# Batched matrix product with a bias and a residual added

A Trainium2 kernel in Tile, and a series of changes to it. Each change is traced through the code, then its result is given.

The kernel computes x @ weight + bias + residual over 8192 rows, in eight groups of eight 128-row subtiles. SP issues every load and store in the sequence of `ORDER`, into and out of slots of the buffer `data`, the bias alone going to `bias_rows`. ACT casts each half group of x to BF16 in `xb`, DVE transposes it in 32 by 32 blocks, and both place the result in one half of `xt`; PE multiplies it with `w_sb` into `po`. DVE adds the residual in its slot of `data`, Pool adds the bias there, and SP stores the slot. Counting semaphores order all of this, and inside the engine loops the `Rising` registers hold the count to wait for.

## The reference

~~~python
import numpy as np
def setup_inputs():
    batch, m, k, n = 16, 512, 1024, 768
    return {
        "x": np.random.randn(batch, m, k).astype(np.float32),
        "weight": np.random.randn(k, n).astype(np.float32),
        "bias": np.random.randn(n).astype(np.float32),
        "residual": np.random.randn(batch, m, n).astype(np.float32),
    }
def reference(x: np.ndarray, weight: np.ndarray, bias: np.ndarray,
              residual: np.ndarray) -> np.ndarray:
    return (np.matmul(x, weight) + bias + residual).astype(np.float32)
import numpy as _np_drawn
_drawn = setup_inputs
def setup_inputs():
    _np_drawn.random.seed(127224572)
    return _drawn()
~~~

## The kernel

This version passes the check below.

~~~python
from contextlib import ExitStack
import concourse.bass as bass
import concourse.tile as tile
from concourse import mybir
from concourse._compat import with_exitstack
FP32 = mybir.dt.float32
BF16 = mybir.dt.bfloat16
U32 = mybir.dt.uint32
P = 128
Q = 32
G = 8
B = 4
ORDER = ("x0a w0 w1 bias x0b r0 x1a x1b r1 x2a x2b r2 x3a x3b r3 x4a x4b st0 st1 r4 x5a x5b r5 "
         "st2 x6a x6b r6 x7a x7b r7 st3 st4+ st6 st7a st7b st7c ").split()
PARTS = {"": (0, 8), "a": (0, 4), "b": (4, 8)}
LAST_PARTS = {"a": (0, 4), "b": (4, 6), "c": (6, 8)}
@with_exitstack
def kernel_body(
    ctx: ExitStack,
    tc: tile.TileContext,
    x: bass.AP,
    weight: bass.AP,
    bias: bass.AP,
    residual: bass.AP,
    out: bass.AP,
):
    nc = tc.nc
    stored = ctx.enter_context(nc.semaphore("st"))
    late = 16 * sum(name[:2] == "st" and int(name[2]) > 2 for name in ORDER)
    nc.scalar.sem_inc(stored, late)
    with tc.tile_critical(name="all", no_gpsimd_drain=True):
        emit(nc, ctx, x, weight, bias, residual, out, stored, late)
    nc.sync.wait_ge(stored, late)
def emit(nc, es, x, weight, bias, residual, out, stored, late):
    x2d = x.flatten_outer_dims()
    res2d = residual.flatten_outer_dims()
    out2d = out.flatten_outer_dims()
    M, K = x2d.shape
    N = weight.shape[1]
    R = K // P
    KH = K // 2
    n_sub = M // P
    n_grp = n_sub // G
    n_bat = n_sub // B
    chunks = [(0, 512), (512, N - 512)]
    sp, act, dve, pool, pe = nc.sync, nc.scalar, nc.vector, nc.gpsimd, nc.tensor
    def sbuf(name, shape, dtype):
        return es.enter_context(nc.sbuf_tensor(name, shape, dtype))
    R_SLOT, X_SLOT = G * N, G * K
    X1, X0 = 4 * R_SLOT, 4 * R_SLOT + X_SLOT
    data = sbuf("data", [P, X0 + X_SLOT], FP32)
    w_sb = sbuf("w_sb", [P, R, N], BF16)
    bias_rows = sbuf("bias_rows", [P, N], FP32)
    bias_bc = sbuf("bias_bc", [P, N], FP32)
    xb = sbuf("xb", [P, 2, B, R // 2, 2 * Q, 2], BF16)
    tq = sbuf("tq", [P, B, R // 2, 2, Q], U32)
    xt = sbuf("xt", [P, 2, B, R // 2, P], U32)
    po = es.enter_context(nc.psum_tensor("po", [P, 4, 1024], FP32))
    sems = {"st": stored}
    def sem(name):
        if name not in sems:
            sems[name] = es.enter_context(nc.semaphore(name))
        return sems[name]
    def wait(eng, name, value):
        eng.wait_ge(sem(name), value)
    class Rising:
        def __init__(self, eng, name, first, step):
            self.eng, self.name, self.step = eng, name, step
            self.reg = eng.alloc_register(f"r_{name}")
            eng.reg_mov(self.reg, first)
        def wait(self):
            self.eng.wait_ge(sem(self.name), self.reg)
            self.eng.reg_add(self.reg, self.reg, self.step)
    EV0, TM0 = 2, 1
    def group(ap, g):
        return ap[g * G * P:(g + 1) * G * P, :].rearrange("(p j) k -> p j k", p=P)
    def span(start, size):
        return data[:, start:start + size] if isinstance(start, int) else data[:, bass.ds(start, size)]
    def x_half(g, half):
        return span(X0 - (g % 2) * X_SLOT + half * (B * K), B * K).rearrange("p (t k) -> p t k", k=K)
    def r_home(g):
        return (g % 4) * R_SLOT + ((g + 1) // n_grp) * (X0 - 3 * R_SLOT)
    def r_rows(start, j, n):
        return span(start + j * N, n * N).rearrange("p (j n) -> p j n", n=N)
    w_stage = span(3 * R_SLOT, R * N).rearrange("p (r n) -> p r n", n=N)
    w_rows = weight.rearrange("(p r) n -> p r n", p=P)
    def xb_words(c):
        return xb[:, c].rearrange("p t j a r -> p (t j a r)").bitcast(U32).rearrange(
            "p (t j q a) -> p t j q a", t=B, j=R // 2, q=2)
    def cast_x(g, half, c):
        part = x_half(g, half)[:, :, c * KH:(c + 1) * KH]
        act.copy(out=xb[:, c],
                 in_=part.rearrange("p t (a j r) -> p t j a r", j=R // 2, r=2)).then_inc(sem("cast"), 1)
    def move_blocks(half, q):
        for m in range(P // Q):
            act.copy(out=xt[q * Q:(q + 1) * Q, half, :, :, m * Q:(m + 1) * Q],
                     in_=tq[m * Q:(m + 1) * Q, :, :, q]).then_inc(sem("mv"), 1)
    act.sem_inc(stored, -late)
    xa, xo = Rising(act, "xa", 16, 16), Rising(act, "xb", 16, 16)
    tm, tqs = Rising(act, "tm", 1, 1), Rising(act, "tq", 1, 1)
    with act.Fori(0, n_grp) as g:
        for half, loaded in ((0, xa), (1, xo)):
            loaded.wait()
            cast_x(g, half, 0)
            tm.wait()
            cast_x(g, half, 1)
            tqs.wait()
            for q in (0, 1):
                move_blocks(half, q)
    def transpose_blocks():
        dve.transpose(out=tq[:], in_=xb_words(0)).then_inc(sem("tq"), 1)
    def transpose_and_move(half):
        for q in (2, 3):
            words = xb_words(1)[:, :, :, q % 2]
            for m in range(P // Q):
                ins = dve.transpose(out=xt[q * Q:(q + 1) * Q, half, :, :, m * Q:(m + 1) * Q],
                                    in_=words[m * Q:(m + 1) * Q])
        ins.then_inc(sem("tm"), 1)
    def evacuate(home, j, n):
        rt = r_rows(home, j, n)
        dve.tensor_add(out=rt, in0=po[:, j % 4:j % 4 + n, :N], in1=rt).then_inc(sem("ev"), 1)
    dve.memset(bias_rows[:], 0.0).then_inc(sem("ev"), EV0)
    dve.sem_inc(sem("tm"), TM0)
    wait(dve, "bias", 16)
    dve.stream_shuffle(out=bias_bc[:], in_=bias_rows[:], mask=[0] * 32).then_inc(sem("bb"), 1)
    cast, pt, res = Rising(dve, "cast", 1, 1), Rising(dve, "pt", 2, 2), Rising(dve, "r", 16, 16)
    with dve.Fori(0, n_grp) as g:
        for half in (0, 1):
            cast.wait()
            transpose_blocks()
            cast.wait()
            transpose_and_move(half)
            if half == 0:
                with dve.If(g > 0):
                    home = r_home(g - 1)
                    for j in (4, 6):
                        pt.wait()
                        evacuate(home, j, 2)
            else:
                res.wait()
                home = r_home(g)
                for j in (0, 2):
                    pt.wait()
                    evacuate(home, j, 2)
    last = r_home(n_grp - 1)
    wait(dve, "pt", n_sub - 2)
    evacuate(last, 4, 2)
    wait(dve, "add", 29)
    for j in (6, 7):
        wait(dve, "pt", n_sub - G + 1 + j)
        evacuate(last, j, 1)
    ev_end = EV0 + n_sub // 2 + 1
    for h in (0, 1):
        part = slice(h * (R // 2), (h + 1) * (R // 2))
        wait(pool, f"w{h}", 16)
        pool.tensor_copy(out=w_sb[:, part, :], in_=w_stage[:, part, :]).then_inc(sem("wc"), 1)
    wait(pool, "bb", 1)
    def add_bias(t):
        rt = r_rows(r_home(t // G), t % G, 2)
        pool.tensor_add(out=rt, in0=rt,
                        in1=bias_bc[:, None, :].to_broadcast((P, 2, N))).then_inc(sem("add"), 1)
    adds = 0
    added = {}
    for t in range(0, n_sub - 2, 2):
        wait(pool, "ev", EV0 + t // 2 + 1)
        add_bias(t)
        adds += 1
        added[t + 1] = adds
        if t == n_sub - G - 2:
            wait(pool, "r", 16 * n_grp)
            add_bias(n_sub - 2)
            adds += 1
            assert adds == 29
    landed = {}
    def load_into(name):
        before = landed.get(name, 0)
        landed[name] = before + 16
        if before:
            wait(sp, name, before)
        return name
    for name in ORDER:
        into = name
        if name == "bias":
            wait(sp, "ev", EV0)
            src, dst = bias[None, :].to_broadcast((P // Q, N)), bias_rows[0:P:Q, :]
        elif name[0] == "w":
            k0 = int(name[1]) * (R // 2)
            src, dst = w_rows[:, k0:k0 + R // 2, :], w_stage[:, k0:k0 + R // 2, :]
        elif name[0] == "x":
            g, part = int(name[1]), name[2:]
            j0, j1 = PARTS[part]
            if g > 1 and part == "a":
                wait(sp, "cast", 2 * (2 * g - 2))
            if g == 3 and part == "a":
                wait(sp, "wc", 2)
            into = load_into(name[0] + part)
            src, dst = group(x2d, g)[:, j0:j1, :], x_half(g, j0 // B)
        elif name[0] == "r":
            g = int(name[1])
            if g == n_grp - 1:
                wait(sp, "cast", 2 * (2 * g))
            elif g > 3:
                wait(sp, f"st{g - 4}", 16)
            into = load_into("r")
            src, dst = group(res2d, g), r_rows(r_home(g), 0, G)
        else:
            g, part = int(name[2]), name[3:]
            n = 2 if part == "+" else 1
            j0, j1 = (LAST_PARTS if g == n_grp - 1 else PARTS)[part.strip("+")]
            end = (g + n - 1) * G + j1
            if end == n_sub:
                wait(sp, "ev", ev_end)
            else:
                wait(sp, "add", added[end - 1])
            src, dst = r_rows(r_home(g), j0, j1 - j0), group(out2d, g)[:, j0:j1, :]
            if n > 1:
                src = span(r_home(g), n * R_SLOT).rearrange("p (g k) -> p g k", g=n)
                dst = out2d[g * G * P:(g + n) * G * P, :].rearrange(
                    "(g p j) n -> p g (j n)", g=n, p=P)
            if g > 2:
                into = "st"
        sp.dma_start(out=dst, in_=src).then_inc(sem(into), 16)
    wait(pe, "wc", 2)
    mv, tm, ev = Rising(pe, "mv", 8, 8), Rising(pe, "tm", TM0 + 1, 1), Rising(pe, "ev", 1, 1)
    with pe.Fori(0, n_bat) as b:
        mv.wait()
        tm.wait()
        for i in range(B):
            if i % 2 == 0:
                ev.wait()
            words = xt[:, bass.ds(b % 2, 1), i].rearrange("p o j m -> p (o j) m").bitcast(
                BF16).rearrange("p j (m r) -> p j r m", r=2)
            for k in range(R):
                lhsT = words[:, k // 2, k % 2, :]
                for c, (n0, nl) in enumerate(chunks):
                    dst, rhs = po[:, i, n0:n0 + nl], w_sb[:, k, n0:n0 + nl]
                    if c == 0:
                        ins = pe.matmul(dst, lhsT=lhsT, rhs=rhs, start=(k == 0), stop=(k == R - 1))
                    else:
                        ins = pe.add_instruction(mybir.InstMatmult(
                            name=nc.get_next_instruction_name(),
                            ins=[pe.lower_ap(rhs), pe.lower_ap(lhsT, for_matmul_weights=True)],
                            outs=[pe.lower_ap(dst)],
                            start_tensor_calc=(k == 0),
                            stop_tensor_calc=(k == R - 1),
                            tile_size=(P, P), tile_position=(0, 0), ldweights=False))
            ins.then_inc(sem("pt"), 1)
_INS = ['x', 'weight', 'bias', 'residual']
_OUTS = [((16, 512, 768), 'float32')]
def kernel(**inputs):
    import numpy as _np
    import concourse.bacc as _bacc
    import concourse.tile as _tile
    from concourse import mybir as _mybir
    from concourse.bass_utils import run_bass_kernel_spmd as _run
    nc = _bacc.Bacc("TRN2", target_bir_lowering=False, num_devices=1)
    arrays, args = {}, []
    for name in _INS:
        a = _np.ascontiguousarray(inputs[name])
        if a.dtype.kind in "iu":
            a = a.astype(_np.int64)
        arrays[f"in_{name}_dram"] = a
        args.append(nc.dram_tensor(f"in_{name}_dram", a.shape, _mybir.dt.from_np(a.dtype), kind="ExternalInput").ap())
    for i, (shape, dtype) in enumerate(_OUTS):
        dt = _mybir.dt.from_np(_np.dtype(dtype))
        args.append(nc.dram_tensor(f"out_{i}_dram", shape, dt, kind="ExternalOutput").ap())
    with _tile.TileContext(nc) as tc:
        kernel_body(tc, *args)
    r = _run(nc, [arrays], core_ids=[0])
    got = tuple(r.results[0][f"out_{i}_dram"] for i in range(len(_OUTS)))
    return got[0]
~~~

## The check

Each version is built for the chip and then run in the instruction-level simulator with its race detector on. The run must end, and the outputs must be finite and agree with the reference within bounds. A version can fail by a data race (a PSUM bank conflict among them), a semaphore race, a deadlock, NaN or inf, wrong values, a read of memory that it has not written, or a refusal by the build. The simulator fills memory that was never written with NaN and refuses most reads of bytes that still belong to an earlier tile. Tile gives a tile its slot at its first write; tiles of one tag take their slots in the order in which the code first writes them, while other ready work may be reordered; a deadlock over slots is found when the kernel is built.

## Change 1, to the kernel above

~~~diff
--- before.py
+++ after.py
@@ -200,7 +200,7 @@
             if g == n_grp - 1:
                 wait(sp, "cast", 2 * (2 * g))
             elif g > 3:
-                wait(sp, f"st{g - 4}", 16)
+                wait(sp, f"st{(g - 4) // 2 * 2}", 16)
             into = load_into("r")
             src, dst = group(res2d, g), r_rows(r_home(g), 0, G)
         else:
~~~

The change makes the residual loads of groups 4 and 5 both wait for `st0`, while group 6 still waits for `st2`. Two things are to be checked: whether the store `st1` has finished reading its slot of `data` before `r5` writes that slot, and whether `r4` and `r6` each wait for the store of the slot that `r_home` gives them.

`st1` reads slot 1 of `data`, and `r_home(5)` gives `r5` that slot. Before `r5`, SP waits for `st0` at 16 and, in `load_into`, for `r` at 80, which `r4` completes. `r4` follows `st1` on SP's queue; both have 128 partitions outermost and use the same sixteen engines. The Trainium skill's page "DMA: Bandwidth & Descriptors" says that a completed descriptor shows an earlier one of its queue to have finished reading, but not writing. The read of slot 1 is over.

`r4` takes slot 0 and names `st0`; `r6` takes slot 2 and `(6 - 4) // 2 * 2` names `st2`. Both match.

The store `st1` raises its own semaphore, because `into = "st"` needs `g > 2`, and `r5` now waits on `st0` in its place. `nc.sync.wait_ge(stored, late)` counts 96 from the six stores of groups 3 to 7. Group 1's rows are unconfirmed at the program's end, which the build refuses. On a chip, later strongly ordered increments on those engines would land after these writes.

Verdict: the build refuses it.

Result: the version was refused by the build.

~~~text
stores: the program may end before its outputs are written: each DMA to an output signals a semaphore, and the program waits for its last value: ['out_0_dram']
~~~

## Change 2, to the kernel above

This one passes the check and is taken as given; a later change starts from it.

~~~diff
--- before.py
+++ after.py
@@ -220,31 +220,32 @@
             if g > 2:
                 into = "st"
         sp.dma_start(out=dst, in_=src).then_inc(sem(into), 16)
+    pe.addr_align(256, offset=0, max_nops=0)
     wait(pe, "wc", 2)
     mv, tm, ev = Rising(pe, "mv", 8, 8), Rising(pe, "tm", TM0 + 1, 1), Rising(pe, "ev", 1, 1)
-    with pe.Fori(0, n_bat) as b:
-        mv.wait()
-        tm.wait()
-        for i in range(B):
-            if i % 2 == 0:
-                ev.wait()
-            words = xt[:, bass.ds(b % 2, 1), i].rearrange("p o j m -> p (o j) m").bitcast(
-                BF16).rearrange("p j (m r) -> p j r m", r=2)
-            for k in range(R):
-                lhsT = words[:, k // 2, k % 2, :]
-                for c, (n0, nl) in enumerate(chunks):
-                    dst, rhs = po[:, i, n0:n0 + nl], w_sb[:, k, n0:n0 + nl]
-                    if c == 0:
-                        ins = pe.matmul(dst, lhsT=lhsT, rhs=rhs, start=(k == 0), stop=(k == R - 1))
-                    else:
-                        ins = pe.add_instruction(mybir.InstMatmult(
-                            name=nc.get_next_instruction_name(),
-                            ins=[pe.lower_ap(rhs), pe.lower_ap(lhsT, for_matmul_weights=True)],
-                            outs=[pe.lower_ap(dst)],
-                            start_tensor_calc=(k == 0),
-                            stop_tensor_calc=(k == R - 1),
-                            tile_size=(P, P), tile_position=(0, 0), ldweights=False))
-            ins.then_inc(sem("pt"), 1)
+    with pe.Fori(0, n_grp):
+        for half in (0, 1):
+            mv.wait()
+            tm.wait()
+            for i in range(B):
+                if i % 2 == 0:
+                    ev.wait()
+                words = xt[:, half, i].bitcast(BF16).rearrange("p j (m r) -> p j r m", r=2)
+                for k in range(R):
+                    lhsT = words[:, k // 2, k % 2, :]
+                    for c, (n0, nl) in enumerate(chunks):
+                        dst, rhs = po[:, i, n0:n0 + nl], w_sb[:, k, n0:n0 + nl]
+                        if c == 0:
+                            ins = pe.matmul(dst, lhsT=lhsT, rhs=rhs, start=(k == 0), stop=(k == R - 1))
+                        else:
+                            ins = pe.add_instruction(mybir.InstMatmult(
+                                name=nc.get_next_instruction_name(),
+                                ins=[pe.lower_ap(rhs), pe.lower_ap(lhsT, for_matmul_weights=True)],
+                                outs=[pe.lower_ap(dst)],
+                                start_tensor_calc=(k == 0),
+                                stop_tensor_calc=(k == R - 1),
+                                tile_size=(P, P), tile_position=(0, 0), ldweights=False))
+                ins.then_inc(sem("pt"), 1)
 _INS = ['x', 'weight', 'bias', 'residual']
 _OUTS = [((16, 512, 768), 'float32')]
 def kernel(**inputs):
~~~

## Change 3, to the kernel above

~~~diff
--- before.py
+++ after.py
@@ -152,7 +152,7 @@
     ev_end = EV0 + n_sub // 2 + 1
     for h in (0, 1):
         part = slice(h * (R // 2), (h + 1) * (R // 2))
-        wait(pool, f"w{h}", 16)
+        wait(pool, "w", 16)
         pool.tensor_copy(out=w_sb[:, part, :], in_=w_stage[:, part, :]).then_inc(sem("wc"), 1)
     wait(pool, "bb", 1)
     def add_bias(t):
@@ -184,8 +184,7 @@
             wait(sp, "ev", EV0)
             src, dst = bias[None, :].to_broadcast((P // Q, N)), bias_rows[0:P:Q, :]
         elif name[0] == "w":
-            k0 = int(name[1]) * (R // 2)
-            src, dst = w_rows[:, k0:k0 + R // 2, :], w_stage[:, k0:k0 + R // 2, :]
+            src, dst = w_rows, w_stage
         elif name[0] == "x":
             g, part = int(name[1]), name[2:]
             j0, j1 = PARTS[part]
~~~

The change makes each weight load move all of `w_rows` into `w_stage` and has both pool copies wait on a semaphore `w`. Two things are to be checked: whether some DMA that `ORDER` issues raises `w` to 16, and whether every write of `w_stage` is ordered against other writes of it and against the pool's reads.

Pool waits with `wait(pool, "w", 16)`. On SP, `into = name` makes the two weight loads raise `w0` and `w1`, each to 16. The semaphore `w` stays at 0, so Pool stops before its first copy and `wc` never rises.

Both loads now have `src, dst = w_rows, w_stage`, which is words 18432 to 24575 of `data` on all partitions. `w1` follows `w0` directly in `ORDER`, and the `w` branch holds no wait, so SP issues the second write without having waited for `w0`. Sharing SP's queue does not help: the Trainium skill's page "DMA: Bandwidth & Descriptors" says that an earlier DMA may still be writing when a later one on its engine completes. The two writes race.

The race is met first, since both loads stand near the head of SP's list, while Pool's stop shows only when every engine has run dry. The two writes carry equal bytes, so a chip would suffer from the stop at `w` and not from the overlap.

Verdict: it fails with a data race.

Result: the version failed with a data race.

~~~text
RaceCondition: Single-core race (core 0)
WRITE(data) without proper synchronization with prior op WRITE(data) that updates w0 to 16, but this WRITE only waited on w0 >= 0. Both are SDMA packets (numbered per (queue, engine) ring, over the whole run, in the order their producers registered them): prior is packets on HWDGE queue of SP (qSPDynamicHW) engines 0,1,2,3,4,5,6,7,8,9,10,11,12,13,14,15 (#1 on engine 0); current is packets on HWDGE queue of SP (qSPDynamicHW) engines 0,1,2,3,4,5,6,7,8,9,10,11,12,13,14,15 (#2 on engine 0): same ring (engine 0), but no packet from #1 up to (not including) #2 carries DMB or WB, and a bit on the lat [cut]
[cut]
~~~

## Change 4, on top of change 2

~~~diff
--- before.py
+++ after.py
@@ -10,6 +10,9 @@
 Q = 32
 G = 8
 B = 4
+K, N = 1024, 768
+R_SLOT, X_SLOT = G * N, G * K
+DATA = 4 * R_SLOT + 2 * X_SLOT
 ORDER = ("x0a w0 w1 bias x0b r0 x1a x1b r1 x2a x2b r2 x3a x3b r3 x4a x4b st0 st1 r4 x5a x5b r5 "
          "st2 x6a x6b r6 x7a x7b r7 st3 st4+ st6 st7a st7b st7c ").split()
 PARTS = {"": (0, 8), "a": (0, 4), "b": (4, 8)}
@@ -28,15 +31,22 @@
     stored = ctx.enter_context(nc.semaphore("st"))
     late = 16 * sum(name[:2] == "st" and int(name[2]) > 2 for name in ORDER)
     nc.scalar.sem_inc(stored, late)
+    data = ctx.enter_context(nc.sbuf_tensor("data", [P, DATA], FP32))
+    at = nc._sbuf_addr_for_side(None) - 4 * DATA
+    head = nc.alloc_sbuf_tensor_at("head", [P, B * K], FP32, offset=at + 4 * (DATA - X_SLOT))
+    first = ctx.enter_context(nc.semaphore("xa"))
+    rows = x.flatten_outer_dims()[:G * P, :].rearrange("(p j) k -> p j k", p=P)[:, :B, :]
+    ins = nc.sync.dma_start(out=head[:].rearrange("p (j k) -> p j k", k=K),
+                            in_=rows).then_inc(first, 16)
+    tc.no_tile_sem_insts.add(ins.ins.name)
     with tc.tile_critical(name="all", no_gpsimd_drain=True):
-        emit(nc, ctx, x, weight, bias, residual, out, stored, late)
-    nc.sync.wait_ge(stored, late)
-def emit(nc, es, x, weight, bias, residual, out, stored, late):
+        emit(nc, ctx, x, weight, bias, residual, out, data, first, stored, late)
+    tc.keep_in_program_order(nc.sync.wait_ge(stored, late))
+def emit(nc, es, x, weight, bias, residual, out, data, first, stored, late):
     x2d = x.flatten_outer_dims()
     res2d = residual.flatten_outer_dims()
     out2d = out.flatten_outer_dims()
-    M, K = x2d.shape
-    N = weight.shape[1]
+    M = x2d.shape[0]
     R = K // P
     KH = K // 2
     n_sub = M // P
@@ -46,9 +56,7 @@
     sp, act, dve, pool, pe = nc.sync, nc.scalar, nc.vector, nc.gpsimd, nc.tensor
     def sbuf(name, shape, dtype):
         return es.enter_context(nc.sbuf_tensor(name, shape, dtype))
-    R_SLOT, X_SLOT = G * N, G * K
-    X1, X0 = 4 * R_SLOT, 4 * R_SLOT + X_SLOT
-    data = sbuf("data", [P, X0 + X_SLOT], FP32)
+    X0 = DATA - X_SLOT
     w_sb = sbuf("w_sb", [P, R, N], BF16)
     bias_rows = sbuf("bias_rows", [P, N], FP32)
     bias_bc = sbuf("bias_bc", [P, N], FP32)
@@ -56,7 +64,7 @@
     tq = sbuf("tq", [P, B, R // 2, 2, Q], U32)
     xt = sbuf("xt", [P, 2, B, R // 2, P], U32)
     po = es.enter_context(nc.psum_tensor("po", [P, 4, 1024], FP32))
-    sems = {"st": stored}
+    sems = {"st": stored, "xa": first}
     def sem(name):
         if name not in sems:
             sems[name] = es.enter_context(nc.semaphore(name))
@@ -171,14 +179,14 @@
             add_bias(n_sub - 2)
             adds += 1
             assert adds == 29
-    landed = {}
+    landed = {"xa": 16}
     def load_into(name):
         before = landed.get(name, 0)
         landed[name] = before + 16
         if before:
             wait(sp, name, before)
         return name
-    for name in ORDER:
+    for name in ORDER[1:]:
         into = name
         if name == "bias":
             wait(sp, "ev", EV0)
@@ -220,7 +228,6 @@
             if g > 2:
                 into = "st"
         sp.dma_start(out=dst, in_=src).then_inc(sem(into), 16)
-    pe.addr_align(256, offset=0, max_nops=0)
     wait(pe, "wc", 2)
     mv, tm, ev = Rising(pe, "mv", 8, 8), Rising(pe, "tm", TM0 + 1, 1), Rising(pe, "ev", 1, 1)
     with pe.Fori(0, n_grp):
~~~

The change issues the first `x` load before the critical section through a tensor `head` placed by address over `data`, and drops `pe.addr_align`. Two things are to be checked: whether `head` covers exactly the bytes that `x_half(0, 0)` reads, and whether the early DMA's count on `xa` orders that write before ACT's first cast, with `landed` and `ORDER[1:]` agreeing.

`DATA` is 4 * 6144 + 2 * 8192 = 40960 words. With `at` as the start of `data`, `head` begins `4 * (DATA - X_SLOT)` bytes in, at word 32768, and holds `B * K` = 4096 words per partition. `x_half(0, 0)` spans 4096 words from `X0 = DATA - X_SLOT`, which is also word 32768. The two ranges coincide.

The early DMA raises `first`, entered in `sems` as `xa`, to 16. ACT's first `xa` wait is for 16, ahead of `cast_x(g, half, 0)`. `landed = {"xa": 16}` makes `x1a` wait for that count, and `ORDER[1:]` leaves `x0a` out, so the counts agree.

What is left is the tensor that owns the bytes. The DMA writes them as `head`, which has its own allocation over part of `data`; ACT's first cast reads them as `data`. The simulator refuses most reads of bytes that belong to another tile, this cast's among them, so this cast is refused although its wait is met. On a chip both names are one address, and the cast would read the loaded rows.

Verdict: it reads memory that it has not written, or goes out of bounds.

Result: the version read memory that it had not written, or went out of bounds.

~~~text
RuntimeError: Attempt to read data for sbuf tensor data (id: 6) accessed memory that's potentially conflicting with
  - head_56 (line 36, id: 7)
~~~

## Change 5, to the kernel above

This one passes the check and is taken as given; some later changes start from it.

~~~diff
--- before.py
+++ after.py
@@ -10,8 +10,8 @@
 Q = 32
 G = 8
 B = 4
-ORDER = ("x0a w0 w1 bias x0b r0 x1a x1b r1 x2a x2b r2 x3a x3b r3 x4a x4b st0 st1 r4 x5a x5b r5 "
-         "st2 x6a x6b r6 x7a x7b r7 st3 st4+ st6 st7a st7b st7c ").split()
+ORDER = ("x0a w0 bias w1 x0b r0 x1a x1b r1 x2 r2 x3 r3 x4 st0 st1 "
+         "r4 x5 r5 st2 x6a x6b r6 x7a x7b r7 st3 st4+ st6 st7a st7b st7c").split()
 PARTS = {"": (0, 8), "a": (0, 4), "b": (4, 8)}
 LAST_PARTS = {"a": (0, 4), "b": (4, 6), "c": (6, 8)}
 @with_exitstack
@@ -53,6 +53,7 @@
     bias_rows = sbuf("bias_rows", [P, N], FP32)
     bias_bc = sbuf("bias_bc", [P, N], FP32)
     xb = sbuf("xb", [P, 2, B, R // 2, 2 * Q, 2], BF16)
+    warm = sbuf("warm", [P, 1], FP32)
     tq = sbuf("tq", [P, B, R // 2, 2, Q], U32)
     xt = sbuf("xt", [P, 2, B, R // 2, P], U32)
     po = es.enter_context(nc.psum_tensor("po", [P, 4, 1024], FP32))
@@ -76,8 +77,8 @@
         return ap[g * G * P:(g + 1) * G * P, :].rearrange("(p j) k -> p j k", p=P)
     def span(start, size):
         return data[:, start:start + size] if isinstance(start, int) else data[:, bass.ds(start, size)]
-    def x_half(g, half):
-        return span(X0 - (g % 2) * X_SLOT + half * (B * K), B * K).rearrange("p (t k) -> p t k", k=K)
+    def x_rows(g, j, n):
+        return span(X0 - (g % 2) * X_SLOT + j * K, n * K).rearrange("p (t k) -> p t k", k=K)
     def r_home(g):
         return (g % 4) * R_SLOT + ((g + 1) // n_grp) * (X0 - 3 * R_SLOT)
     def r_rows(start, j, n):
@@ -88,7 +89,7 @@
         return xb[:, c].rearrange("p t j a r -> p (t j a r)").bitcast(U32).rearrange(
             "p (t j q a) -> p t j q a", t=B, j=R // 2, q=2)
     def cast_x(g, half, c):
-        part = x_half(g, half)[:, :, c * KH:(c + 1) * KH]
+        part = x_rows(g, half * B, B)[:, :, c * KH:(c + 1) * KH]
         act.copy(out=xb[:, c],
                  in_=part.rearrange("p t (a j r) -> p t j a r", j=R // 2, r=2)).then_inc(sem("cast"), 1)
     def move_blocks(half, q):
@@ -96,6 +97,7 @@
             act.copy(out=xt[q * Q:(q + 1) * Q, half, :, :, m * Q:(m + 1) * Q],
                      in_=tq[m * Q:(m + 1) * Q, :, :, q]).then_inc(sem("mv"), 1)
     act.sem_inc(stored, -late)
+    act.copy(out=warm[:], in_=nc.const_aps.tensor(0.0, [P, 1], FP32))
     xa, xo = Rising(act, "xa", 16, 16), Rising(act, "xb", 16, 16)
     tm, tqs = Rising(act, "tm", 1, 1), Rising(act, "tq", 1, 1)
     with act.Fori(0, n_grp) as g:
@@ -189,12 +191,15 @@
         elif name[0] == "x":
             g, part = int(name[1]), name[2:]
             j0, j1 = PARTS[part]
-            if g > 1 and part == "a":
+            if g > 1 and part != "b":
                 wait(sp, "cast", 2 * (2 * g - 2))
-            if g == 3 and part == "a":
+            if g == 3:
                 wait(sp, "wc", 2)
-            into = load_into(name[0] + part)
-            src, dst = group(x2d, g)[:, j0:j1, :], x_half(g, j0 // B)
+                whole = 16 * sum(n[0] == "x" and len(n) == 2 for n in ORDER)
+                sp.sem_inc(sem("xb"), whole)
+                landed["xb"] += whole
+            into = load_into("xb" if part == "b" else "xa")
+            src, dst = group(x2d, g)[:, j0:j1, :], x_rows(g, j0, j1 - j0)
         elif name[0] == "r":
             g = int(name[1])
             if g == n_grp - 1:
~~~

## Change 6, on top of change 5

~~~diff
--- before.py
+++ after.py
@@ -10,7 +10,7 @@
 Q = 32
 G = 8
 B = 4
-ORDER = ("x0a w0 bias w1 x0b r0 x1a x1b r1 x2 r2 x3 r3 x4 st0 st1 "
+ORDER = ("x0a w0 bias w1 x0b r0 x1a x1b r1 x2 r2 x3 r3 x4 st0+ "
          "r4 x5 r5 st2 x6a x6b r6 x7a x7b r7 st3 st4+ st6 st7a st7b st7c").split()
 PARTS = {"": (0, 8), "a": (0, 4), "b": (4, 8)}
 LAST_PARTS = {"a": (0, 4), "b": (4, 6), "c": (6, 8)}
@@ -74,7 +74,7 @@
             self.eng.reg_add(self.reg, self.reg, self.step)
     EV0, TM0 = 2, 1
     def group(ap, g):
-        return ap[g * G * P:(g + 1) * G * P, :].rearrange("(p j) k -> p j k", p=P)
+        return ap.rearrange("(p g j) k -> p g j k", p=P, j=G)[:, g]
     def span(start, size):
         return data[:, start:start + size] if isinstance(start, int) else data[:, bass.ds(start, size)]
     def x_rows(g, j, n):
@@ -97,7 +97,6 @@
             act.copy(out=xt[q * Q:(q + 1) * Q, half, :, :, m * Q:(m + 1) * Q],
                      in_=tq[m * Q:(m + 1) * Q, :, :, q]).then_inc(sem("mv"), 1)
     act.sem_inc(stored, -late)
-    act.copy(out=warm[:], in_=nc.const_aps.tensor(0.0, [P, 1], FP32))
     xa, xo = Rising(act, "xa", 16, 16), Rising(act, "xb", 16, 16)
     tm, tqs = Rising(act, "tm", 1, 1), Rising(act, "tq", 1, 1)
     with act.Fori(0, n_grp) as g:
@@ -181,7 +180,7 @@
             wait(sp, name, before)
         return name
     for name in ORDER:
-        into = name
+        into = name.rstrip("+")
         if name == "bias":
             wait(sp, "ev", EV0)
             src, dst = bias[None, :].to_broadcast((P // Q, N)), bias_rows[0:P:Q, :]
@@ -205,7 +204,7 @@
             if g == n_grp - 1:
                 wait(sp, "cast", 2 * (2 * g))
             elif g > 3:
-                wait(sp, f"st{g - 4}", 16)
+                wait(sp, f"st{(g - 4) // 2 * 2}", 16)
             into = load_into("r")
             src, dst = group(res2d, g), r_rows(r_home(g), 0, G)
         else:
@@ -220,8 +219,7 @@
             src, dst = r_rows(r_home(g), j0, j1 - j0), group(out2d, g)[:, j0:j1, :]
             if n > 1:
                 src = span(r_home(g), n * R_SLOT).rearrange("p (g k) -> p g k", g=n)
-                dst = out2d[g * G * P:(g + n) * G * P, :].rearrange(
-                    "(g p j) n -> p g (j n)", g=n, p=P)
+                dst = out2d.rearrange("(p g j) n -> p g (j n)", p=P, j=G)[:, g:g + n]
             if g > 2:
                 into = "st"
         sp.dma_start(out=dst, in_=src).then_inc(sem(into), 16)
~~~

The change assigns rows to groups by `(p g j)`, merges `st0` and `st1` into `st0+` counted on `st0`, and drops the copy into `warm`. Two things are to be checked: whether `x`, `residual` and `out` all use the same row mapping, fused stores included, and whether `r4`, `r5` and `r6` each wait on a semaphore raised by the store that read their slot.

`group` maps partition p, group g and subtile j to row 64 * p + 8 * g + j. The loads of `x` and `residual` and the one-group stores go through it. Two-group stores take `out2d.rearrange("(p g j) n -> p g (j n)", p=P, j=G)[:, g:g + n]`, the same row formula with j and n merged into 6144 words. `st0+` reads slots 0 and 1 of `data`, which hold groups 0 and 1, and `st4+` reads those slots for groups 4 and 5. All three tensors agree.

`name.rstrip("+")` makes `st0+` raise `st0`, after `add` reaches `added[15]` = 8, the adds of both groups. Those need `ev` at 10, which DVE reaches in half 0 of group 2, whose `x2` stands before `st0+` on SP. `r4` and `r5` write slots 0 and 1, and `(g - 4) // 2 * 2` is 0 for both, so they wait for `st0`; `r6` writes slot 2 and waits for `st2`. The six later stores bring `st` to 96. The dropped copy wrote only `warm`.

Verdict: it passes the check.

Result: the version passed the check.

## Change 7, on top of change 5

This one passes the check and is taken as given; a later change starts from it.

~~~diff
--- before.py
+++ after.py
@@ -225,31 +225,42 @@
             if g > 2:
                 into = "st"
         sp.dma_start(out=dst, in_=src).then_inc(sem(into), 16)
+    half_bytes = B * (R // 2) * P * 4
+    xt_end = nc.lookup_mloc(xt).addr + (P - 1) * 4
+    step = pe.alloc_register("step")
+    pe.reg_mov(step, half_bytes)
+    at = {}
+    for i in range(B):
+        for k in range(R):
+            at[i, k] = pe.alloc_register(f"at_{i}_{k}")
+            pe.reg_add(at[i, k], pe.zero_reg, xt_end + (i * (R // 2) + k // 2) * P * 4 + k % 2 * 2)
+    def stationary(i, k):
+        name = at[i, k].name
+        return mybir.RegisterAccessPattern(
+            ap=[[half_bytes, P], [2, P]], dtype=BF16, memsetref="xt_set", regref=name,
+            is_regloc_offset=False, reg_ap_offset=name, const_ap_offset=0, const_sub_tensor_id=0)
     wait(pe, "wc", 2)
     mv, tm, ev = Rising(pe, "mv", 8, 8), Rising(pe, "tm", TM0 + 1, 1), Rising(pe, "ev", 1, 1)
-    with pe.Fori(0, n_bat) as b:
+    with pe.Fori(0, n_bat):
         mv.wait()
         tm.wait()
         for i in range(B):
             if i % 2 == 0:
                 ev.wait()
-            words = xt[:, bass.ds(b % 2, 1), i].rearrange("p o j m -> p (o j) m").bitcast(
-                BF16).rearrange("p j (m r) -> p j r m", r=2)
             for k in range(R):
-                lhsT = words[:, k // 2, k % 2, :]
                 for c, (n0, nl) in enumerate(chunks):
-                    dst, rhs = po[:, i, n0:n0 + nl], w_sb[:, k, n0:n0 + nl]
-                    if c == 0:
-                        ins = pe.matmul(dst, lhsT=lhsT, rhs=rhs, start=(k == 0), stop=(k == R - 1))
-                    else:
-                        ins = pe.add_instruction(mybir.InstMatmult(
-                            name=nc.get_next_instruction_name(),
-                            ins=[pe.lower_ap(rhs), pe.lower_ap(lhsT, for_matmul_weights=True)],
-                            outs=[pe.lower_ap(dst)],
-                            start_tensor_calc=(k == 0),
-                            stop_tensor_calc=(k == R - 1),
-                            tile_size=(P, P), tile_position=(0, 0), ldweights=False))
+                    ins = pe.add_instruction(mybir.InstMatmult(
+                        name=nc.get_next_instruction_name(),
+                        ins=[pe.lower_ap(w_sb[:, k, n0:n0 + nl]), stationary(i, k)],
+                        outs=[pe.lower_ap(po[:, i, n0:n0 + nl])],
+                        start_tensor_calc=(k == 0),
+                        stop_tensor_calc=(k == R - 1),
+                        tile_size=(P, P), tile_position=(0, 0),
+                        ldweights=None if c == 0 else False))
             ins.then_inc(sem("pt"), 1)
+        for reg in at.values():
+            pe.reg_add(reg, reg, step)
+        pe.reg_sub(step, pe.zero_reg, step)
 _INS = ['x', 'weight', 'bias', 'residual']
 _OUTS = [((16, 512, 768), 'float32')]
 def kernel(**inputs):
~~~

## Change 8, on top of change 7

~~~diff
--- before.py
+++ after.py
@@ -10,8 +10,8 @@
 Q = 32
 G = 8
 B = 4
-ORDER = ("x0a w0 bias w1 x0b r0 x1a x1b r1 x2 r2 x3 r3 x4 st0 st1 "
-         "r4 x5 r5 st2 x6a x6b r6 x7a x7b r7 st3 st4+ st6 st7a st7b st7c").split()
+ORDER = ("x0a w0 w1 bias x0b r0 x1a x1b r1 x2a x2b r2 x3a x3b r3 x4a x4b st0 st1 r4 x5a x5b r5 "
+         "st2 x6a x6b r6 x7a x7b r7 st3 st4+ st6 st7a st7b st7c ").split()
 PARTS = {"": (0, 8), "a": (0, 4), "b": (4, 8)}
 LAST_PARTS = {"a": (0, 4), "b": (4, 6), "c": (6, 8)}
 @with_exitstack
@@ -53,7 +53,6 @@
     bias_rows = sbuf("bias_rows", [P, N], FP32)
     bias_bc = sbuf("bias_bc", [P, N], FP32)
     xb = sbuf("xb", [P, 2, B, R // 2, 2 * Q, 2], BF16)
-    warm = sbuf("warm", [P, 1], FP32)
     tq = sbuf("tq", [P, B, R // 2, 2, Q], U32)
     xt = sbuf("xt", [P, 2, B, R // 2, P], U32)
     po = es.enter_context(nc.psum_tensor("po", [P, 4, 1024], FP32))
@@ -77,8 +76,8 @@
         return ap[g * G * P:(g + 1) * G * P, :].rearrange("(p j) k -> p j k", p=P)
     def span(start, size):
         return data[:, start:start + size] if isinstance(start, int) else data[:, bass.ds(start, size)]
-    def x_rows(g, j, n):
-        return span(X0 - (g % 2) * X_SLOT + j * K, n * K).rearrange("p (t k) -> p t k", k=K)
+    def x_half(g, half):
+        return span(X0 - (g % 2) * X_SLOT + half * (B * K), B * K).rearrange("p (t k) -> p t k", k=K)
     def r_home(g):
         return (g % 4) * R_SLOT + ((g + 1) // n_grp) * (X0 - 3 * R_SLOT)
     def r_rows(start, j, n):
@@ -89,7 +88,7 @@
         return xb[:, c].rearrange("p t j a r -> p (t j a r)").bitcast(U32).rearrange(
             "p (t j q a) -> p t j q a", t=B, j=R // 2, q=2)
     def cast_x(g, half, c):
-        part = x_rows(g, half * B, B)[:, :, c * KH:(c + 1) * KH]
+        part = x_half(g, half)[:, :, c * KH:(c + 1) * KH]
         act.copy(out=xb[:, c],
                  in_=part.rearrange("p t (a j r) -> p t j a r", j=R // 2, r=2)).then_inc(sem("cast"), 1)
     def move_blocks(half, q):
@@ -97,7 +96,6 @@
             act.copy(out=xt[q * Q:(q + 1) * Q, half, :, :, m * Q:(m + 1) * Q],
                      in_=tq[m * Q:(m + 1) * Q, :, :, q]).then_inc(sem("mv"), 1)
     act.sem_inc(stored, -late)
-    act.copy(out=warm[:], in_=nc.const_aps.tensor(0.0, [P, 1], FP32))
     xa, xo = Rising(act, "xa", 16, 16), Rising(act, "xb", 16, 16)
     tm, tqs = Rising(act, "tm", 1, 1), Rising(act, "tq", 1, 1)
     with act.Fori(0, n_grp) as g:
@@ -191,15 +189,12 @@
         elif name[0] == "x":
             g, part = int(name[1]), name[2:]
             j0, j1 = PARTS[part]
-            if g > 1 and part != "b":
+            if g > 1 and part == "a":
                 wait(sp, "cast", 2 * (2 * g - 2))
-            if g == 3:
+            if g == 3 and part == "a":
                 wait(sp, "wc", 2)
-                whole = 16 * sum(n[0] == "x" and len(n) == 2 for n in ORDER)
-                sp.sem_inc(sem("xb"), whole)
-                landed["xb"] += whole
-            into = load_into("xb" if part == "b" else "xa")
-            src, dst = group(x2d, g)[:, j0:j1, :], x_rows(g, j0, j1 - j0)
+            into = load_into(name[0] + part)
+            src, dst = group(x2d, g)[:, j0:j1, :], x_half(g, j0 // B)
         elif name[0] == "r":
             g = int(name[1])
             if g == n_grp - 1:
~~~

The change returns `ORDER` and the `x` loads to half-group form and removes `warm`, keeping the register-addressed stationary operand. Two things are to be checked: whether the `xa` and `xb` counts match ACT's `Rising` waits with no `sp.sem_inc`, and whether `xt_end` and the `at` registers still address `xt` once the SBUF layout has shifted.

Each `x{g}a` adds 16 to `xa` and each `x{g}b` adds 16 to `xb`, through `load_into(name[0] + part)`. ACT's two `Rising` waits start at 16 and step by 16, once per group, so wait g + 1 on each is met by that group's own half, and both end at 128. `load_into` holds the next load on a semaphore until the last has landed. Slot reuse waits at part `a`, for `cast` at 4 * (g - 1), and part `b` follows it on SP.

`xt_end = nc.lookup_mloc(xt).addr + (P - 1) * 4` takes the address that `xt` has in this build, so the 32 `at` registers move with it when `warm` leaves the layout. Their offsets, `(i * (R // 2) + k // 2) * P * 4 + k % 2 * 2`, depend only on the shape of `xt`, which is the same as in the version it starts from. `half_bytes` is 4 * 4 * 128 * 4 = 8192, one half. Batch 0 uses half 0, the registers then gain 8192, and `pe.reg_sub(step, pe.zero_reg, step)` turns the next step back. Batch b thus reads half b % 2, which `mv` at 8 * (b + 1) and `tm` at b + 2 announce.

Verdict: it passes the check.

Result: the version passed the check.

## Change 9, on top of change 6

~~~diff
--- before.py
+++ after.py
@@ -97,6 +97,7 @@
             act.copy(out=xt[q * Q:(q + 1) * Q, half, :, :, m * Q:(m + 1) * Q],
                      in_=tq[m * Q:(m + 1) * Q, :, :, q]).then_inc(sem("mv"), 1)
     act.sem_inc(stored, -late)
+    act.copy(out=warm[:], in_=nc.const_aps.tensor(0.0, [P, 1], FP32))
     xa, xo = Rising(act, "xa", 16, 16), Rising(act, "xb", 16, 16)
     tm, tqs = Rising(act, "tm", 1, 1), Rising(act, "tq", 1, 1)
     with act.Fori(0, n_grp) as g:
@@ -219,7 +220,8 @@
             src, dst = r_rows(r_home(g), j0, j1 - j0), group(out2d, g)[:, j0:j1, :]
             if n > 1:
                 src = span(r_home(g), n * R_SLOT).rearrange("p (g k) -> p g k", g=n)
-                dst = out2d.rearrange("(p g j) n -> p g (j n)", p=P, j=G)[:, g:g + n]
+                dst = out2d[g * G * P:(g + n) * G * P, :].rearrange(
+                    "(g p j) n -> p g (j n)", g=n, p=P)
             if g > 2:
                 into = "st"
         sp.dma_start(out=dst, in_=src).then_inc(sem(into), 16)
~~~

The change restores the ACT copy into `warm` and writes the destination of two-group stores with the `(g p j)` row order. Two things are to be checked: whether `st0+` and `st4+` write the rows of `out` that `group` used when loading `x` and `residual`, and whether all stores together write every row of `out` exactly once.

`group` loads row 64 * p + 8 * g + j into partition p. The two-group destination, with `"(g p j) n -> p g (j n)"`, writes row 1024 * g + 8 * p + j. Group 0, partition 1, subtile 0 was loaded from row 64 and leaves for row 8. The rows disagree for `st0+` and `st4+`.

`st0+` covers rows 0 to 2047 and `st4+` rows 4096 to 6143, while one-group stores keep the formula of `group`. Row 2048 belongs to group 0 and is left out. Row 4120 = 64 * 64 + 24 is written by `st3` and lies inside `st4+` as well. Between these two stores SP waits only for `add` at 24, which counts Pool's adds; `st3` reports on `st`, which SP awaits after the last store. The two writes of `out` are unordered and race.

`st2` overlaps both wide stores too, but `r4` waits for `st0` before it, and `r6` waits for `st2` before `st4+`. The misplaced rows are a second fault, seen only when finished outputs are compared; the race is met while the stores run.

Verdict: it fails with a data race.

Result: the version failed with a data race.

~~~text
RaceCondition: Single-core race (core 0)
WRITE(out_0_dram) without proper synchronization with prior op WRITE(out_0_dram) that updates st to 16, but this WRITE only waited on st >= 0 since its last clear or decrement (96 increments before that are not counted). Both are SDMA packets (numbered per (queue, engine) ring, over the whole run, in the order their producers registered them): prior is packets on HWDGE queue of SP (qSPDynamicHW) engines 0,1,2,3,4,5,6,7,8,9,10,11,12,13,14,15 (#25 on engine 0); current is packets on HWDGE queue of SP (qSPDynamicHW) engines 0,1,2,3,4,5,6,7,8,9,10,11,12,13,14,15 (#26 on engine 0): the two DMAs spr [cut]
[cut]
~~~
